# A change to a kernel

A Trainium2 kernel in Tile. Each change is traced through the code before it is run; then its result is given, and at the end why.

## The inputs

From the reference program:

~~~python
D_MODEL = 1024
BATCH = 1
SEQ = 256
DEPTH = 4
N_MIXERS = 3
N_META = 16
BLOCK = 128
FRONT_PAD = BLOCK - N_META
EPS = 1e-6
ROPE_THETA = 10000.0
A_HEADS = 16
A_KV = 4
A_HD = 64
A_WIN = 128
A_W = A_HEADS * A_HD
A_KVW = A_KV * A_HD
A_IN = A_W + 2 * A_KVW + A_W
B_HEADS = 8
B_DK = 128
B_DV = 256
B_CONV = 4
B_QK = B_HEADS * B_DK
B_W = B_HEADS * B_DV
B_SIZES = (B_QK, B_QK, B_W, B_HEADS, B_HEADS, B_W, B_W)
B_IN = sum(B_SIZES)
C_HEADS = 8
C_DK = 128
C_DV = 128
C_CHUNK = 64
C_K = C_HEADS * C_DK
C_W = C_HEADS * C_DV
C_SIZES = (C_K, C_K, C_W, C_W)
C_IN = sum(C_SIZES)
N_A = (DEPTH + 2) // 3
N_B = (DEPTH + 1) // 3
N_C = DEPTH // 3
DEPTH_2 = 2
HEAD_DIM = 64
N_HEADS_MOBA = 4
N_HEADS_FOX = 4
N_HEADS_MLA = 4
N_HEADS_DIL = 4
W_MOBA = N_HEADS_MOBA * HEAD_DIM
W_FOX = N_HEADS_FOX * HEAD_DIM
W_DIL = N_HEADS_DIL * HEAD_DIM
MOBA_BLOCK = 256
MOBA_TOPK = 3
MOBA_Q_CHUNK = 64
Q_BLOCK = 128
MLA_Q_RANK = 192
MLA_KV_RANK = 128
MLA_NOPE_DIM = 64
MLA_ROPE_DIM = 32
def setup_inputs(seed=0):
    out = dict(first_inputs(seed))
    for name, value in second_inputs(seed + 1).items():
        if name != "x":
            out[name + "_2"] = value
    return out
def setup_inputs(seed=0):
    import zlib
    import numpy as np
    out = dict(_drawn_inputs(seed))
    spreads = {}
    factors = {'a_q_gain': 4.284,
     'a_k_gain': 4.012,
     'a_sinks': 5.639,
     'b_conv_b': 3.737,
     'c_gamma': 8.0,
     'b_forget_2': 5.495,
     'g_mla_q_2': 8.0,
     'g_mla_kv_2': 7.887,
     'g_post_mix_2': 3.051,
     'g_pre_ffn_2': 2.691,
     'g_post_ffn_2': 3.953}
    for name, (base, spread) in spreads.items():
        noise = np.random.default_rng([zlib.crc32(name.encode()), seed]).standard_normal(out[name].shape)
        drawn = base * np.exp(spread * noise) if base else spread * noise
        out[name] = __import__('jax').numpy.asarray(drawn.astype(out[name].dtype))
    for name, factor in factors.items():
        out[name] = (out[name] * factor).astype(out[name].dtype)
    return out
~~~

## The kernel

This version passes the check below. Parts that the changes do not touch are left out, as marked.

~~~python
from contextlib import ExitStack
import numpy as np
import concourse.bass as bass
import concourse.tile as tile
from concourse import mybir
from concourse._compat import with_exitstack
F32 = mybir.dt.float32
F32R = mybir.dt.float32r
BF = mybir.dt.bfloat16
I32 = mybir.dt.int32
U8 = mybir.dt.uint8
AF = mybir.ActivationFunctionType
ALU = mybir.AluOpType
AX = mybir.AxisListType.X
P = 128
DM = 1024
KD = DM // P
NM = 16
S = 256
T = NM + S
EPS = 1e-6
# ... lines 22 to 30 stand in the diff
BANKS = ("mm", "s", "mm", "s", "mm", "t", "g")
THETA = 10000.0
WB = 4
WR = 5
PB = {"mm": 3, "s": 2, "t": 1, "g": 1, "a": 1}
BLOCKS = ((0, 16), (16, 144), (144, 272))
MT = "fi"
def _tile_order():
    seq = []
    for i in range(4):
        if i in (0, 3):
            seq += [(f"a{i}", KD, 2)] * 10 + [(f"ao{i}", 4, 4)] * 4
        elif i == 1:
            seq += [("bg", KD, 1)] + [("b", KD, 2)] * 32 + [("bo", 14, 1)] * 8 + [("bo", 2, 8)]
# ... lines 45 to 52 stand in the diff
def _cols(kt, nt):
    return kt * nt * P if kt else UPC
def _wtotal():
    return sum(P * _cols(kt, nt) for _, kt, nt in _tile_order())
class Cols:
    def __init__(self):
        self.n = 0
        self.at = {}
        self.size = {}
    def add(self, name, n):
        self.at[name] = self.n
        self.size[name] = n
        self.n += n
        return self
SM = Cols()
for _n, _c in (("ng", 32), ("gpm", 16), ("gqm", 16), ("gpf", 16), ("gqf", 16), ("aqg", 2), ("akg", 2),
               ("sink", 32), ("convw", 64), ("convb", 16), ("gb", 1), ("hg", 16), ("gam", 32), ("og", 8),
               ("bf", 2), ("gq", 4), ("gkv", 2)):
    SM.add(_n, _c)
CS = Cols()
for _n, _c in (("ident", 128), ("blk", 128), ("permH", 128), ("E", 32), ("cosA", T), ("sinA", T), ("sel0", 16),
               ("inv", 1), ("sgnH", 2), ("sgnM", 1), ("selM", 1), ("selN", 1),
               ("cm", T), ("permM", 128), ("ones192", 128), ("dilN", 384)):
    CS.add(_n, _c)
CB = Cols()
for _n, _c in (("identb", 128), ("A1", 144), ("A2", 256), ("causal", 128), ("dil", 256)):
    CB.add(_n, _c)
def _constants():
    c = np.zeros((P, CS.n), np.float32)
    cb = np.zeros((P, CB.n), np.float32)
    def put(name, a):
        if name in CB.at:
            cb[:, CB.at[name]:CB.at[name] + a.shape[1]] = a
        else:
            c[:, CS.at[name]:CS.at[name] + a.shape[1]] = a
    p = np.arange(P)
    put("ident", np.eye(P, dtype=np.float32))
    put("identb", np.eye(P, dtype=np.float32))
    put("blk", (p[:, None] // 64 == p[None] // 64).astype(np.float32))
    perm = np.zeros((P, P), np.float32)
    perm[(p // 64) * 64 + (p % 64 + 32) % 64, p] = 1.0
    put("permH", perm)
    pm = np.zeros((P, P), np.float32)
    for m in range(64, 96):
        pm[64 + (m - 64 + 16) % 32, m] = 1.0
    put("permM", pm)
    o = np.zeros((P, P), np.float32)
    o[:64] = 1.0
    put("ones192", o)
# ... lines 102 to 105 left out
    put("E", e.reshape(P, 32))
# ... lines 107 to 147 left out
    return c, (cb.view(np.uint32) >> 16).astype(np.uint16).view(np.int32), m.reshape(P, 8 * T).view(np.int32)
def _inv2pi_pieces():
    from fractions import Fraction
# ... lines 151 to 154 left out
    for _ in range(5):
# ... lines 156 to 163 left out
def kernel_body(ctx: ExitStack, tc: tile.TileContext, xt: bass.AP, pos: bass.AP, small: bass.AP,
# ... lines 165 to 177 left out
    HT = cp.tile([P, KD, T], F32, name="HT")
    for k in range(0, KD, 2):
# ... lines 180 to 210 left out
    seq = order or _tile_order()
    state = {"i": 0, "off": 0, "n": 0}
    SUB = 8
    def POOL(tag, n):
        return tag[0] == "a" and n >= 3 or tag[0] == "i" and n >= 3 or tag[:2] == "up" or tag[0] == "f" and n == 2
    class Chunk:
        def __init__(self, kt, n):
            self.kt = kt
            self.parts = []
        def hi(self, b):
            return self.parts[b // SUB][0][:, (b % SUB) * P:(b % SUB + 1) * P]
        def lo(self, b):
            return self.parts[b // SUB][1][:, (b % SUB) * P:(b % SUB + 1) * P]
    def chunk(tag):
        t, kt, nt = seq[state["i"]]
# ... lines 226 to 232 left out
        for c0 in range(0, n, SUB * P):
# ... lines 234 to 236 left out
            more = state["n"] in MORE and tag[0] in MT
            pool, x, bufs = (acc["pool"], "x", 2) if more else (wp, "w", WB)
# ... lines 239 to 244 left out
            eng = G if POOL(tag, state["n"]) and not more else V
            with ExitStack() as es:
                if more and "lo" in acc:
# ... lines 248 to 251 left out
            c.parts.append((hi, lo))
        return c
    def mm3(ps, c, b, xh, xl, first, last):
        PE.matmul(ps, c.hi(b), xh, start=first, stop=False)
        PE.matmul(ps, c.hi(b), xl, start=False, stop=False)
        PE.matmul(ps, c.lo(b), xh, start=False, stop=last)
    early = []
    def proj(c, m, X, t0, t1, k0=0, tag=None):
        ps = mx(tag or (early.pop(0) if early else "mm"))
# ... lines 261 to 264 left out
    def halves(c, m, X, t0, t1, k0=0):
        ps = mx(early.pop(0) if early else "mm")
        for k in range(c.kt):
            mm3(ps[:, :t1 - t0], c, m * c.kt + k, X[0][:, k0 + k, t0:t1], X[1][:, k0 + k, t0:t1], k == 0,
                k == c.kt - 1)
            if k == c.kt // 2 - 1:
                yield
        yield ps[:, :t1 - t0]
# ... lines 273 to 287 left out
    def spread(ps, r, col, cuts):
        done = 0
        for b, c0 in enumerate(cuts):
            PE.matmul(ps[:, done:c0 + P], r[:, col + b:col + b + 1].to_broadcast([P, P]),
                      K["ident"][:, done - c0:], start=True, stop=True)
            done = c0 + P
    CUT_T, CUT_S = (0, 128, 144), (0, 128)
    XH = cp.tile([P, KD, T], F32R, name="XH")
    XL = cp.tile([P, KD, T], F32R, name="XL")
    def mview(wk, n, w):
        return (wk.tile([P, n, w], F32R, name="MH", bufs=1), wk.tile([P, n, w], F32R, name="ML", bufs=1))
    def sum_squares(ps, k, src, wk, n, late=False, cuts=None):
        sq = wk.tile([P, n if late else T], F32, name="nsq", bufs=KD if late else 3)
        act(sq[:, :n], src, AF.Square)
        if late:
            acc["sq"] = acc["sq"] + [sq] if k else [sq]
            if k == KD - 1:
# ... lines 305 to 310 left out
        elif k < KD - 1:
# ... lines 312 to 317 left out
    def keep_warm(src, n):
        ps = mx("s")
        for _ in range(n):
            PE.matmul(ps[:, :P], ones, src[:, :P], start=True, stop=True)
    def sum_late(ps, k, src, wk):
# ... lines 323 to 329 left out
        elif k < KD - 1:
# ... lines 331 to 337 left out
    def norm_in(wk, g, gi, t0, upd=None, cuts=None):
        n = T - t0
        state["n"] = 0
        ps = mx("a")[:, :n]
# ... lines 342 to 344 left out
        with ExitStack() as es:
# ... lines 346 to 348 left out
            for k in range(KD):
# ... lines 350 to 357 left out
            if upd:
                lo(KD - 2)
                lo(KD - 1)
        if cuts:
            R = wk.tile([P, T], F32, name="R", bufs=1)
            rs = wk.tile([P, 3, len(cuts)], F32, name="rtok", bufs=1)
            V.tensor_scalar(rs[:, 0], ps[:, :len(cuts)], 1.0 / DM, EPS, op0=ALU.mult, op1=ALU.add)
# ... lines 365 to 370 left out
        V.tensor_scalar(Vv[:, t0:], ps, 1.0 / DM, EPS, op0=ALU.mult, op1=ALU.add)
        R = wk.tile([P, T], F32, name="R", bufs=1)
# ... lines 373 to 382 left out
    def split_scaled(M, k, sl, src, c):
        hi, lo = M[0][:, k, sl], M[1][:, k, sl]
        act(hi, src, AF.Copy, scale=c)
        V.scalar_tensor_tensor(lo, src, c, hi.bitcast(F32), op0=ALU.mult, op1=ALU.subtract)
    def layer_a(i, j):
# ... lines 388 to 390 left out
        with tc.tile_pool(name=f"A{i}", bufs=2, reuse_waits="tile") as wk:
# ... lines 392 to 396 left out
            M = mview(wk, 8, T)
            sc = [0]
            for hf in range(2):
# ... lines 400 to 430 left out
                vt = wk.tile([P, 3, P], F32, name="vt")
# ... lines 432 to 434 left out
                nc.scalar.copy(vt[:NM, 0, :], pt[:NM, :P])
                nc.scalar.copy(vt[:, 1:3, :], pt[:, P:3 * P].rearrange("p (a b) -> p a b", a=2))
# ... lines 437 to 469 left out
                if not last:
# ... lines 471 to 499 left out
                    for x in range(2):
                        PE.matmul(po[64 * x:64 * x + 64, :64], vt[:NM, 0, 64 * x:64 * x + 64],
                                  pT0[:NM, 64 * x:64 * x + 64], start=True, stop=True)
                    nc.scalar.copy(OS[:, 4 * hf:4 * hf + 4, 0:NM], po[:, :64].rearrange("p (h k) -> p h k", h=4))
                for bq in (1, 2):
# ... lines 505 to 546 left out
                    for x in range(2):
                        for y in range(2):
                            kk = NM if (bq == 1 and y == 0) else P
                            PE.matmul(po[64 * x:64 * x + 64, :], vt[:kk, bq - 1 + y, 64 * x:64 * x + 64],
                                      pT[:kk, y, x].rearrange("p n t -> p (n t)"), start=y == 0, stop=y == 1)
                    nc.scalar.copy(OS[:, 4 * hf:4 * hf + 4, qs], po.rearrange("p (h k) -> p h k", h=4))
            for n in range(8):
# ... lines 554 to 559 left out
                split_scaled(M, n, slice(q0, T), OS[:, n, q0:], 0.5)
            w_out(f"ao{i}", ((4, 4), (4, 4)), M, q0)
    def by_parts(tag, parts, M, q0, q1, take):
        k0 = 0
        for x, (kt, nt) in enumerate(parts):
            for n in range(KD):
                if n % nt == 0:
                    c = chunk(tag)
                assert c.kt == kt
                take(x, n, proj(c, n % nt, M, q0, q1, k0))
                yield
            k0 += kt
    def add_out(q0):
        def take(x, n, ps):
            V.tensor_add(HT[:, n, q0:], HT[:, n, q0:], ps)
        return take
    def w_out(tag, parts, M, q0):
        for _ in by_parts(tag, parts, M, q0, T, add_out(q0)):
            pass
    def layer_b():
        with tc.tile_pool(name="B", bufs=2, reuse_waits="tile") as wk:
            R, _ = norm_in(wk, "ng", 8, 0, cuts=CUT_T)
            M = mview(wk, 16, T)
# ... lines 583 to 621 left out
            for h in range(8):
# ... lines 623 to 655 left out
                vt = wk.tile([P, 3, 2, P], F32, name="vt")
                for n in range(2):
# ... lines 658 to 663 left out
                    nc.scalar.copy(vt[:NM, 0, n, :], pt[:NM, :P])
                    nc.scalar.copy(vt[:, 1:3, n, :], pt[:, P:3 * P].rearrange("p (a b) -> p a b", a=2))
# ... lines 666 to 693 left out
                for n in range(2):
                    pn = mx("a")
                    contract(pn, vt[:NM, 0, n], vt[:, 1, n], vt[:, 2, n])
# ... lines 697 to 710 left out
                for n in range(2):
# ... lines 712 to 716 left out
                    split_scaled(M, 2 * h + n, slice(0, T), n2[:, n], 0.25)
            w_out("bo", ((14, 1), (2, 8)), M, 0)
    def layer_c():
        with tc.tile_pool(name="C", bufs=2, reuse_waits="tile") as wk:
            R, _ = norm_in(wk, "ng", 16, 0, cuts=CUT_T)
            M = mview(wk, 8, T)
# ... lines 723 to 742 left out
            def nxt():
# ... lines 744 to 746 left out
                yield from halves(tiles["c"], (tiles["n"] - 1) % 2, (XH, XL), 0, T)
                while late and late[0][0] <= tiles["n"]:
                    late.pop(0)[1]()
            def steps_of(use):
                def run():
                    for ps in nxt():
                        if ps is None:
                            yield
                        else:
                            use(ps)
                    yield
                return run
            def make(h):
# ... lines 760 to 763 left out
                def f_(ps):
# ... lines 765 to 771 left out
                    PT = wk.tile([P, 400], F32, name="PT", bufs=4)
# ... lines 773 to 776 left out
                def v_(ps):
                    vr = wk.tile([P, T], F32, name="vr")
                    V.tensor_mul(vr, ps, R)
                    def turn():
                        vt = wk.tile([P, 3, P], F32, name="vt", bufs=4)
# ... lines 782 to 784 left out
                        nc.scalar.copy(vt[:NM, 0, :], pt[:NM, :P])
                        nc.scalar.copy(vt[:, 1:3, :], pt[:, P:3 * P].rearrange("p (a b) -> p a b", a=2))
                        s["vt"] = vt
# ... lines 788 to 818 left out
            def finish(hs):
# ... lines 820 to 832 left out
                def values(s):
                    vt, PT, pm = s["vt"], s["PT"], s["pm"]
                    po = mx("a")
                    PE.matmul(po[:, :T], vt[:NM, 0], pm[:NM], start=True, stop=False)
                    PE.matmul(po[:, 16:T], vt[:, 1], PT[:, 144:400], start=False, stop=False)
                    PE.matmul(po[:, 144:T], vt[:, 2], PT[:, 16:144], start=False, stop=True)
# ... lines 839 to 853 left out
                def out(s):
# ... lines 855 to 857 left out
                    split_scaled(M, s["h"], slice(0, T), s["o2"], 0.25)
# ... lines 859 to 864 left out
            def output():
                for x, _ in enumerate(by_parts("co", ((4, 4), (2, 8), (2, 8)), M, 0, T, add_out(0))):
                    if x < KD or x % 2:
                        yield
            outs = output()
            fill = [(todo[1], 16), (todo[2], 16), (todo[3][:6], 12), (todo[3][6:] + [lambda: outs], 16)]
            with tc.manual_schedule(engines={mybir.EngineType.PE}):
                for f in todo[0]:
                    for _ in f():
                        pass
                rest = []
                for p in range(4):
# ... lines 877 to 879 left out
                    more = (None for f in fill[p][0] for _ in f())
                    n = 0
                    for i, f in enumerate(steps):
                        f()
                        if rest and i % 2:
                            rest.pop(0)()
                        while n * len(steps) < fill[p][1] * (i + 1):
                            next(more, None)
                            n += 1
                    if p < 3:
                        for _ in more:
                            pass
                    rest = finish(pairs[p])
                for _ in outs:
# ... lines 894 to 915 left out
            for c in INV2PI:
                G.tensor_scalar(pr, src, c, None, op0=ALU.mult)
                frac(pr)
                if c == INV2PI[0]:
                    frac(pr)
                G.tensor_tensor(tr, tr, pr, op=ALU.add)
        frac(tr)
        def fold(x):
            G.tensor_scalar(pr, x, 0.5, None, op0=ALU.is_gt)
            G.tensor_tensor(x, x, pr, op=ALU.subtract)
            G.tensor_scalar(pr, x, -0.5, None, op0=ALU.is_lt)
            G.tensor_tensor(x, x, pr, op=ALU.add)
            G.tensor_scalar(x, x, 0.49999994, -0.49999994, op0=ALU.min, op1=ALU.max)
        cs_ = pi_.bitcast(F32)
        G.tensor_scalar(cs_, tr, 0.25, None, op0=ALU.add)
        frac(cs_)
        fold(cs_)
        fold(tr)
        rt["tmp"] = (cs_, tr)
    def rope_finish():
        cs_, tr = rt["tmp"]
        tp = 6.2831850
        act(cs_, cs_, AF.Sin, scale=tp)
        act(tr, tr, AF.Sin, scale=tp)
        for x in range(4):
            xs = slice(32 * x, 32 * x + 32)
            G.tensor_copy(rt["cosH"][xs], cs_[0:32])
            G.tensor_scalar(rt["sinH"][xs], tr[0:32], K["sgnH"][0:32, x % 2:x % 2 + 1], None, op0=ALU.mult)
        G.tensor_scalar(rt["sinM"], tr, K["sgnM"], None, op0=ALU.mult)
        G.tensor_scalar(rt["cosK"], cs_, K["selM"], None, op0=ALU.mult)
        G.tensor_scalar(rt["cosM"], rt["cosK"], K["selN"], None, op0=ALU.add)
    Y = cp.tile([P, KD, S], F32, name="Y")
    RP = cp.tile([P, 3, 2], F32, name="RP")
    def post_norm(wk, tag, M, g, gi, down=False, step=None):
        pss = mx("a")[:, :S]
        if down:
            for n in range(KD):
                ps = mx("mm")[:, :S]
                for x in range(2):
                    c = chunk(tag)
                    for k in range(11):
                        mm3(ps, c, k, M[0][:, 11 * x + k, :], M[1][:, 11 * x + k, :], x + k == 0,
                            x == 1 and k == 10)
                sum_late(pss, n, ps, wk)
                nc.scalar.copy(Y[:, n], ps)
        else:
            def take(x, n, ps):
                if x == 0:
# ... lines 964 to 972 stand in the diff
            V.scalar_tensor_tensor(RP[:, 0], pss[:, 2:4], 1.0 / DM, RP[:, 2], op0=ALU.mult, op1=ALU.add)
            rsqrt(RP[:, 1], RP[:, 2], RP[:, 0])
            acc["rs"] = mx("g")[:, :S]
            spread(acc["rs"], RP[:, 1], 0, CUT_S)
        def tile_(k, eng):
            V.scalar_tensor_tensor(Y[:, k], Y[:, k], smc(g, gi + k), acc["rs"], op0=ALU.mult, op1=ALU.mult)
            eng.tensor_tensor(HT[:, k, NM:], HT[:, k, NM:], Y[:, k], op=ALU.add)
        return begin, tile_
    class Flow:
        def __init__(self, start):
            self.t = self.now = self.n = 0
            self.due = []
            self.start = start
            self.turn = 0
        def later(self, units, fn):
            self.n += 1
            self.due.append((max(self.now, self.start) + units, self.n, fn))
        def in_turn(self, units, gap, fn):
            at = max(max(self.now, self.start) + units, self.turn)
            self.turn = at + gap
            self.n += 1
            self.due.append((at, self.n, fn))
        def unit(self, w=1):
            self.t += w
            while self.due and min(self.due)[0] <= self.t:
                x = min(self.due)
                self.due.remove(x)
# ... lines 1000 to 1008 stand in the diff
        with tc.tile_pool(name=f"M{l}", bufs=2, reuse_waits="tile") as wk:
            acc["pool"] = wk
            Rf, _ = norm_in(wk, "gpm", 8 * l, NM, upd, CUT_S if upd else None)
            R = Rf[:, NM:]
            M = mview(wk, 8, S)
            if "causal" not in K:
                load_consts(("permM", "ones192", "dilN"), "cl")
                if "identb" not in K:
# ... lines 1017 to 1022 stand in the diff
                if tiles["n"] % 2 == 0:
                    tiles["c"] = chunk(tg)
                tiles["n"] += 1
                for ps in halves(tiles["c"], (tiles["n"] - 1) % 2, X, NM, T):
                    if ps is not None:
                        use(ps)
                    yield 1
            def together(uses):
                cs = [chunk(tg) for _ in range(len(uses) // 2)]
                tiles["n"] = len(uses)
                ps = [mx(early.pop(0))[:, :S] for _ in uses]
                for k in range(KD):
                    for x in range(len(uses)):
                        mm3(ps[x], cs[x // 2], x % 2 * KD + k, X[0][:, k, NM:], X[1][:, k, NM:], k == 0, k == KD - 1)
                    yield len(uses) / 4
                for f, p in zip(uses, ps):
                    f(p)
            def W(name, w=S, bufs=2):
                return wk.tile([P, w], F32, name=name, bufs=bufs)
            def rope(src, cos, sin, perm, dst=None):
                pr = mx("g")
                PE.matmul(pr[:, :S], perm, src, start=True, stop=True)
                a, b = W("ra"), W("rb")
                V.tensor_mul(a, src, cos)
                V.tensor_mul(b, pr[:, :S], sin)
                if dst is not None:
                    V.tensor_add(dst, a, b)
                return a, b
            zc, zx, zk = (W(n, bufs=1) for n in ("zc", "zx", "zk"))
            lat = {}
            def lat_norm(name, parts, n):
                pss = mx("g")
                for y, (t, o, _) in enumerate(parts):
                    sq = wk.tile([P, S if upd else T], F32, name="nsq", bufs=KD if upd else 3)[:, :S]
                    act(sq, t, AF.Square)
                    PE.matmul(pss[:, :S], o, sq, start=y == 0, stop=y == len(parts) - 1)
                qv = W("qv", bufs=1)
                V.tensor_scalar(qv, pss[:, :S], 1.0 / n, EPS, op0=ALU.mult, op1=ALU.add)
                rs = W("rs", bufs=1)
                tmp = W("rtm")
                rsqrt(rs, tmp, qv)
                res = []
                for y, (t, _, g) in enumerate(parts):
                    u = W("lu")
                    V.scalar_tensor_tensor(u, t, g, rs, op0=ALU.mult, op1=ALU.mult)
                    hi = wk.tile([P, S], F32R, name=f"lh{n}{y}", bufs=1)
                    lo = wk.tile([P, S], F32R, name=f"ll{n}{y}", bufs=1)
                    nc.scalar.copy(hi, u)
# ... lines 1071 to 1098 left out
            def latents(q_):
                uses = [lambda ps, t=t: V.tensor_mul(t, ps, R) for t in (zc, zx, zk)]
                yield from together(uses + [q_])
                fl.later(D_LQ, lambda: lat_norm("q", [(zc, ones, smc("gq", 2 * l)),
                                                      (zx, K["ones192"], smc("gq", 2 * l + 1))], 192))
                fl.later(D_LK, lambda: lat_norm("k", [(zk, ones, smc("gkv", l))], 128))
                fl.later(D_FG, gates)
                fl.later(D_FG + D_FT, gates_turn)
            def value(ps, scaled, then):
                vr = W("vr")
                if scaled:
                    V.tensor_mul(vr, ps, R)
                else:
                    nc.scalar.copy(vr, ps)
                def turn():
                    vt = wk.tile([P, 2, P], F32, name="vt", bufs=3)
                    pt = mx("t")
                    for y in range(2):
                        PE.transpose(pt[:, y * P:(y + 1) * P], vr[:, y * P:(y + 1) * P], K["ident"])
                    nc.scalar.copy(vt, pt[:, :S].rearrange("p (a b) -> p a b", a=2))
                    then(vt)
                fl.later(D_VT, turn)
            def attend(kind, mt, p, qf, vt):
                pts = [wk.tile([P, 2, S], F32, name="pT0"), wk.tile([P, 2, P], F32, name="pT1")]
                def scores(b):
# ... lines 1124 to 1126 left out
                    qf(sv, b, nk)
                    if kind == "dil" and b == 1:
                        PE.matmul(sv, K["identb"], K["dil"][:, None, :].to_broadcast([P, 2, S]), start=False,
                                  stop=True)
                    else:
                        PE.matmul(sv[:, :, b * P:nk], K["identb"], K["causal"][:, None, :].to_broadcast([P, 2, P]),
                                  start=False, stop=True)
                    st = wk.tile([P, 6], F32, name="st", bufs=3)
                    nm, dn, rd = (st[:, 2 * x:2 * x + 2] for x in range(3))
                    if kind == "fox":
                        sb = wk.tile([P, 2, S], F32, name="sb", bufs=1)
                        for x in range(2):
                            h = 2 * p + x
                            tb = W("tb")
                            G.tensor_scalar(tb[:, :nk], nb[:, h, :nk], cumT[:, b, h:h + 1], None, op0=ALU.add)
                            V.tensor_tensor(sb[:, x, :nk], sv[:, x], tb[:, :nk], op=ALU.add)
                        sv = sb[:, :, :nk]
                    V.tensor_reduce(nm, sv, axis=AX, op=ALU.max, negate=True)
                    p_ = wk.tile([P, 2, S], F32, name="p_")
                    for x in range(2):
                        if kind == "dil":
                            act(p_[:, x, :nk], sv[:, x], AF.Exp, bias=nm[:, x:x + 1])
                            V.scalar_tensor_tensor(p_[:, x, :nk], p_[:, x, :nk], 1.0,
                                                   K["dilN"][:, P * b:P * b + nk], op0=ALU.mult, op1=ALU.mult,
                                                   accum_out=dn[:, x:x + 1])
                        else:
                            act(p_[:, x, :nk], sv[:, x], AF.Exp, bias=nm[:, x:x + 1], accum_out=dn[:, x:x + 1])
                    V.reciprocal(rd, dn)
                    for x in range(2):
                        V.tensor_scalar(p_[:, x, :nk], p_[:, x, :nk], rd[:, x:x + 1], None, op0=ALU.mult)
                    fl.later(D_PT, lambda: turn(b, p_))
                    if b == 0:
                        fl.later(D_ST, lambda: scores(1))
                def turn(b, p_):
                    pt = mx("t")
                    for y in range(b + 1):
                        for x in range(2):
                            PE.transpose(pt[:, (2 * y + x) * P:(2 * y + x + 1) * P], p_[:, x, y * P:(y + 1) * P],
                                         K["ident"])
                    ptv = pt.rearrange("p (y x t) -> p y x t", y=2, x=2)
                    nc.scalar.copy(pts[0][:, :, b * P:(b + 1) * P], ptv[:, 0])
                    if b == 1:
                        nc.scalar.copy(pts[1], ptv[:, 1])
                        fl.later(D_VA, values)
                def values():
                    po = mx("a")
                    for x in range(2):
                        xs = slice(64 * x, 64 * x + 64)
                        PE.matmul(po[xs, :S], vt[:, 0, xs], pts[0][:, x], start=True, stop=False)
                    for x in range(2):
                        xs = slice(64 * x, 64 * x + 64)
                        PE.matmul(po[xs, P:S], vt[:, 1, xs], pts[1][:, x], start=False, stop=True)
# ... lines 1179 to 1184 stand in the diff
                def q_(ps):
                    qr = W("qr", bufs=3)
                    V.scalar_tensor_tensor(qr, ps, 0.125, R, op0=ALU.mult, op1=ALU.mult)
                    if kind == "fox":
                        d["q"] = qr
                        return
                    d["q"] = W("q_", bufs=3)
                    fl.later(D_QT, lambda: rope(qr, rt["cosH"], rt["sinH"], K["permH"], d["q"]))
                def k_(ps):
                    kp = wk.tile([P, 2, S], F32, name="kp")
                    d["k"] = kp
                    G.memset(kp[64:128, 0, :], 0.0)
                    G.memset(kp[0:64, 1, :], 0.0)
                    if kind == "fox":
                        for x in range(2):
                            xs = slice(64 * x, 64 * x + 64)
                            V.tensor_mul(kp[xs, x, :], ps[xs], R[xs])
                        return
                    kr_ = W("krr")
                    V.tensor_mul(kr_, ps, R)
                    def turn():
                        a, b = rope(kr_, rt["cosH"], rt["sinH"], K["permH"])
                        for x in range(2):
                            xs = slice(64 * x, 64 * x + 64)
                            V.tensor_add(kp[xs, x, :], a[xs], b[xs])
                    fl.later(D_QT, turn)
                def qf(sv, b, nk):
                    PE.matmul(sv, d["q"][:, b * P:(b + 1) * P], d["k"][:, :, :nk], start=True, stop=False)
                if kind == "dil" and p == 0:
                    yield from latents(q_)
                else:
                    yield from tile_(q_)
                yield from tile_(k_)
                yield from tile_(lambda ps: value(ps, True, lambda vt: fl.in_turn(
                    D_SC, GAP, attend(kind, base + p, p, qf, vt))))
            def latent():
                kr = W("kr", bufs=1)
                rope(zx, rt["cosK"], rt["sinM"], K["permM"], kr)
                cu = chunk(f"up{l}")
                SCM = 96.0 ** -0.5
                ql, kl = Y[:, 0:4], Y[:, 4:8]
                cq, ck = lat["q"], lat["k"]
                for h in range(4):
                    ps = mx("mm")[:, :S]
                    for k in range(2):
                        mm3(ps, cu, 4 * k + h, cq[k][0], cq[k][1], k == 0, k == 1)
                    qs = W("qr", bufs=3)
                    act(qs, ps, AF.Copy, scale=SCM)
                    fl.later(D_QT, lambda qs=qs, h=h: rope(qs, rt["cosM"], rt["sinM"], K["permM"], ql[:, h]))
                    yield 0.5
                for h in range(4):
                    ps = mx("mm")[:, :S]
                    mm3(ps, cu, 8 + h, ck[0][0], ck[0][1], True, True)
                    V.tensor_add(kl[:, h], ps, kr)
                    yield 0.25
                for p in range(2):
                    ps = mx("mm")[:, :S]
                    mm3(ps, cu, 12 + p, ck[0][0], ck[0][1], True, True)
                    def qf(sv, b, nk, p=p):
# ... lines 1244 to 1270 stand in the diff
        with tc.tile_pool(name=f"F{l}", bufs=2, reuse_waits="tile") as wk:
            acc["pool"] = wk
            Rf, _ = norm_in(wk, "gpf", 8 * l, NM, upd, CUT_S)
            R = Rf[:, NM:]
            M = mview(wk, NFF, S)
            for n in range(NFF):
                c = chunk(f"f{l}")
                psg = proj(c, 0, X, NM, T, tag=BANKS[2 * n % 7])
                psu = proj(c, 1, X, NM, T, tag=BANKS[(2 * n + 1) % 7])
                gs = wk.tile([P, S], F32, name="gs")
                silu2(wk, gs, psg, R, "g")
                V.tensor_mul(gs, gs, R)
                V.tensor_mul(gs, gs, psu)
                split_scaled(M, n, slice(0, S), gs, 0.5)
            return post_norm(wk, f"d{l}", M, "gqf", 8 * l, down=True)
    upd = None
    for st in stages:
        if st == 0:
            layer_a(0, 0)
        elif st == "r":
            first_consts()
            with tc.tile_pool(name="rope", bufs=1) as rp:
                rope_tables(rp)
                rope_finish()
        elif st == 1:
            with tc.tile_pool(name="rope", bufs=1, reuse_waits="tile") as rp:
                layer_b()
                with tc.issue_after(rt["after"]):
                    rope_tables(rp)
                rope_finish()
        elif st == 2:
            layer_c()
        elif st == 3:
            layer_a(3, 1)
        elif st in (4, 6):
            upd = layer_mix((st - 4) // 2, upd)
        elif st in (5, 7):
            upd = layer_ffn((st - 5) // 2, upd)
    if upd:
        with tc.manual_schedule(engines=ENG):
            upd[0]()
            for k in range(KD):
                upd[1](k, V if k % 2 else G)
                nc.sync.dma_start(out[:, k, :], HT[:, k, T - out.shape[2]:])
    else:
        nc.sync.dma_start(out, HT[:, :, T - out.shape[2]:])
def _lay_out(a):
    f = {k: np.ascontiguousarray(v) for k, v in a.items()}
    r = np.arange
    def tiles(w, cols, nt):
# ... lines 1321 to 1323 left out
        w = w.reshape(kt, P, ntt, P)
        res = []
        for c in range(0, ntt, nt):
            res.append(np.ascontiguousarray(w[:, :, c:c + nt].transpose(1, 2, 0, 3)).reshape(-1))
        return res
    def by_parts(w, cut):
        res, k = [], 0
        for kt, nt in cut:
            res += tiles(w[k * P:(k + kt) * P], None, nt)
            k += kt
        return res
    parts = {}
# ... lines 1336 to 1338 left out
            for x in range(2):
                h = 8 * hf + 4 * x + n
                qcols.append(r(64 * h, 64 * h + 64))
    qcols = np.concatenate(qcols)
    zoff = 1024 + 512
    acol = []
    for hf in range(2):
        acol += [1024 + r(128 * hf, 128 * hf + 128), 1280 + r(128 * hf, 128 * hf + 128),
                 qcols[512 * hf:512 * hf + 512]]
    acol = np.concatenate(acol + [zoff + qcols])
    for i, j in ((0, 0), (3, 1)):
        parts[f"a{i}"] = tiles(f["a_w_in"][j], acol, 2)
        parts[f"ao{i}"] = by_parts(f["a_w_out"][j][qcols], ((4, 4), (4, 4)))
    bw = f["b_w_in"][0]
    gate = np.zeros((DM, P), np.float32)
    gate[:, 0:8] = bw[:, 4096:4104]
    gate[:, 32:40] = bw[:, 4104:4112]
    parts["bg"] = tiles(gate, None, 1)
    bcol = []
    for h in range(8):
        bcol += [r(128 * h, 128 * h + 128), 1024 + r(128 * h, 128 * h + 128), 2048 + r(256 * h, 256 * h + 256),
                 4112 + r(256 * h, 256 * h + 256), 6160 + r(256 * h, 256 * h + 256)]
    parts["b"] = tiles(bw, np.concatenate(bcol), 2)
    parts["bo"] = by_parts(f["b_w_out"][0], ((14, 1), (2, 8)))
    ctil = [(h, s) for h in range(6) for s in range(4)]
    ctil += [(h, s) for h in (6, 7) for s in range(3)] + [(6, 3), (7, 3)]
    ccol = np.concatenate([1024 * s + r(128 * h, 128 * h + 128) for h, s in ctil])
    parts["c"] = tiles(f["c_w_in"][0], ccol, 2)
    parts["co"] = by_parts(f["c_w_out"][0], ((4, 4), (2, 8), (2, 8)))
    for l in range(2):
        w = f["w_in_2"][l]
        x = np.zeros((DM, P), np.float32)
        x[:, 0:64] = w[:, 1540 + 128:1540 + 192]
        x[:, 64:96] = w[:, 1860:1892]
        x[:, 96:100] = w[:, 1536:1540]
        cols = [w[:, 1540:1668], x, w[:, 1732:1860]]
        for base in (1892, 768, 0):
            for p in range(2):
                for s in range(3):
                    o = base + 256 * s + 128 * p
                    cols.append(w[:, o:o + 128])
        parts[f"i{l}"] = tiles(np.concatenate(cols, 1), None, 2)
        qu = np.zeros((2, P, 4, P), np.float32)
        wq = f["w_mla_q_up_2"][l].reshape(192, 4, 96)
        qu[0, :, :, :96] = wq[:128]
        qu[1, :64, :, :96] = wq[128:]
        wk = f["w_mla_kv_up_2"][l].reshape(P, 4, 128)
        ku = np.zeros((P, 4, P), np.float32)
        ku[:, :, :64] = wk[:, :, :64]
# ... lines 1388 to 1394 stand in the diff
        parts[f"d{l}"] = [np.ascontiguousarray(d[x, :, :, n].transpose(1, 0, 2)).reshape(-1)
                          for n in range(KD) for x in range(2)]
    use = {k: 0 for k in parts}
    flat = []
    for tag, _, _ in _tile_order():
        flat.append(parts[tag][use[tag]])
        use[tag] += 1
    wts = np.concatenate(flat)
    xt = np.concatenate([f["meta"], f["x"][0]], 0).T.reshape(KD, P, T).transpose(1, 0, 2)
    s = np.zeros((P, SM.n), np.float32)
    def put(name, v):
        s[:, SM.at[name]:SM.at[name] + v.shape[1]] = v
    def feat(v):
        return v.reshape(-1, P).T
    put("ng", feat(f["norm_gain"]))
    put("gpm", feat(f["g_pre_mix_2"]))
    put("gqm", feat(f["g_post_mix_2"]))
    put("gpf", feat(f["g_pre_ffn_2"]))
    put("gqf", feat(f["g_post_ffn_2"]))
    put("aqg", np.concatenate([f["a_q_gain"]] * 2, 1).T)
    put("akg", np.concatenate([f["a_k_gain"]] * 2, 1).T)
    hord = np.array([8 * hf + 4 * x + n for hf in range(2) for n in range(4) for x in range(2)])
    put("sink", np.broadcast_to(f["a_sinks"][:, hord].reshape(1, 32), (P, 32)))
    put("convw", feat(f["b_conv_w"][0]))
    put("convb", feat(f["b_conv_b"][0]))
    gb = np.zeros((P, 1), np.float32)
    gb[0:8, 0] = f["b_gate_bias"][0, :8]
    gb[32:40, 0] = f["b_gate_bias"][0, 8:]
    put("gb", gb)
    put("hg", feat(f["b_h_gain"][0]))
    put("gam", f["c_gamma"].reshape(4, KD, P).transpose(2, 1, 0).reshape(P, 32))
    put("og", feat(f["c_o_gain"][0]))
    bf = np.zeros((P, 2), np.float32)
    bf[96:100] = f["b_forget_2"].T
    put("bf", bf)
    gq = np.zeros((P, 4), np.float32)
    for l in range(2):
        gq[:, 2 * l] = f["g_mla_q_2"][l, :128]
        gq[:64, 2 * l + 1] = f["g_mla_q_2"][l, 128:]
    put("gq", gq)
    put("gkv", f["g_mla_kv_2"].T)
    c, cb, cm = _constants()
    return {"xt": np.ascontiguousarray(xt), "pos": f["positions_2"], "small": s, "cst": c, "cstb": cb, "cstm": cm, "wts": wts}
_OUT_SHAPE = (P, KD, S)
def kernel(**inputs):
    import concourse.bacc as _bacc
    import concourse.tile as _tile
    from concourse import mybir as _mybir
    from concourse.bass_utils import run_bass_kernel_spmd as _run
# ... lines 1444 to 1455 left out
    return np.ascontiguousarray(got.transpose(2, 1, 0)).reshape(1, S, DM)
~~~

## The check

Each version is built for the chip and then run in the instruction-level simulator with its race detector on. The run must end, and the outputs must be finite and agree with the reference within bounds. A version can fail by a data race, a semaphore race, a deadlock, NaN or inf, wrong values, a read of memory that it has not written, or a refusal by the build. The simulator fills memory that was never written with NaN and refuses most reads of bytes that still belong to an earlier tile. Tile gives a tile its slot at its first write; tiles of one tag take their slots in the order in which the code first writes them, while other ready work may be reordered; a deadlock over slots is found when the kernel is built.

## Change 1, to the kernel above

~~~diff
--- before.py
+++ after.py
@@ -22,9 +22,9 @@
 NEG = -1e30
 NFF = 22
 LATE = 7
-MT = "f"
-D_LQ, D_LK, D_FG, D_FT = 1, 2, 3, 4
-D_QT, D_VT, D_SC, D_ST, D_PT, D_VA, GAP, START = 1.5, 1.5, 2, 1, 3, 1.5, 4, 12
+MT = "fi"
+D_LQ, D_LK, D_FG, D_FT = 7, 9, 3, 6
+D_QT, D_VT, D_SC, D_ST, D_PT, D_VA, GAP, START = 1.5, 1.5, 2, 1, 3, 1.5, 4, 13
 CH = (4, 0)
 MORE = (3,)
 HOLD = 3
@@ -45,8 +45,8 @@
         else:
             seq += [("c", KD, 2)] * 16 + [("co", 4, 4)] * 2 + [("co", 2, 8)] * 2
     for l in range(2):
-        seq += [(f"i{l}", KD, 2)] * 5 + [(f"up{l}", 0, 0)] + [(f"i{l}", KD, 2)] * 5 + [(f"i{l}", KD, 1)]
-        seq += [(f"o{l}", 6, 2)] * 4 + [(f"o{l}", 2, 8)] + [(f"f{l}", KD, 2)] * NFF
+        seq += [(f"i{l}", KD, 2)] * 8 + [(f"up{l}", 0, 0)] + [(f"i{l}", KD, 2)] * 2 + [(f"i{l}", KD, 1)]
+        seq += [(f"o{l}", 4, 4)] * 2 + [(f"o{l}", 2, 8)] * 2 + [(f"f{l}", KD, 2)] * NFF
         seq += [(f"d{l}", 11, 1)] * 16
     return seq
 UPC = 2 * 512 + 768
@@ -964,9 +964,10 @@
                     nc.scalar.copy(Y[:, n], ps)
                 else:
                     V.tensor_add(Y[:, n], Y[:, n], ps)
+                if x == 2:
                     sum_late(pss, n, Y[:, n], wk)
                 step(x, n)
-            for _ in by_parts(tag, ((6, 2), (2, 8)), M, 0, S, take):
+            for _ in by_parts(tag, ((4, 4), (2, 8), (2, 8)), M, 0, S, take):
                 pass
         def begin():
             V.tensor_scalar(RP[:, 2], pss[:, :2], 1.0 / DM, EPS, op0=ALU.mult, op1=ALU.add)
@@ -1000,9 +1001,6 @@
                 self.now = x[0]
                 x[2]()
             self.now = self.t
-        def rest(self):
-            while self.due:
-                self.unit()
     def layer_mix(l, upd):
         tg = f"i{l}"
         X = (XH, XL)
@@ -1017,6 +1015,7 @@
                     load_masks(("identb",), "cd")
                 load_masks(("causal", "dil"), "cb")
             tiles = {"n": 0, "c": None}
+            done = set()
             early[:] = ["mm", "mm", "mm", "s", "s", "t"]
             fl = Flow(START)
             def tile_(use):
@@ -1179,6 +1178,7 @@
                     hi, lo = M[0][:, mt, :], M[1][:, mt, :]
                     nc.scalar.copy(hi, po[:, :S])
                     V.tensor_sub(lo, po[:, :S], hi.bitcast(F32))
+                    done.add(mt)
                 return lambda: scores(0)
             def heads(kind, base, p):
                 d = {}
@@ -1244,27 +1244,29 @@
                         for x in range(2):
                             PE.matmul(sv[:, x], ql[:, 2 * p + x, b * P:(b + 1) * P], kl[:, 2 * p + x, :nk], start=x == 0,
                                       stop=False)
-                    value(ps, False, lambda vt, p=p, qf=qf: fl.in_turn(D_SC, GAP, attend("mla", 2 + p, p, qf, vt)))
+                    value(ps, False, lambda vt, p=p, qf=qf: fl.in_turn(D_SC, GAP, attend("mla", 4 + p, p, qf, vt)))
                     yield 0.25
             def units():
                 for p in range(2):
                     yield from heads("dil", 0, p)
-                more = heads("fox", 4, 0)
+                for p in range(2):
+                    yield from heads("fox", 2, p)
+                more = heads("moba", 6, 0)
                 for _ in range(2):
                     yield next(more)
                 yield from latent()
                 yield from more
-                yield from heads("fox", 4, 1)
-                for p in range(2):
-                    yield from heads("moba", 6, p)
+                yield from heads("moba", 6, 1)
             with tc.manual_schedule(engines={mybir.EngineType.PE}):
                 for w in units():
                     fl.unit(w)
+                while not done.issuperset(range(4)):
+                    fl.unit(0.5)
                 def step(x, n):
-                    if x == 0:
-                        fl.unit(1.5)
-                    if n == KD - 1:
-                        fl.rest()
+                    if x < 2:
+                        fl.unit(1 - x / 2)
+                    while n == KD - 1 and not done.issuperset(range(4, (6, 8, 8)[x])):
+                        fl.unit(0.5)
                 return post_norm(wk, f"o{l}", M, "gqm", 8 * l, step=step)
     def layer_ffn(l, upd):
         X = (XH, XL)
@@ -1388,7 +1390,7 @@
         vu = np.ascontiguousarray(wk[:, :, 64:])
         parts[f"up{l}"] = [np.concatenate([qu.transpose(1, 0, 2, 3).reshape(P, 1024), ku.reshape(P, 512),
                                            vu.reshape(P, 256)], 1).reshape(-1)]
-        parts[f"o{l}"] = by_parts(f["w_out_2"][l].reshape(4, 256, DM)[[3, 2, 1, 0]].reshape(DM, DM), ((6, 2), (2, 8)))
+        parts[f"o{l}"] = by_parts(f["w_out_2"][l].reshape(4, 256, DM)[[3, 1, 2, 0]].reshape(DM, DM), ((4, 4), (2, 8), (2, 8)))
         gu = np.stack([f["w_gate_2"][l].reshape(DM, NFF, P), f["w_up_2"][l].reshape(DM, NFF, P)], 2)
         parts[f"f{l}"] = tiles(gu.reshape(DM, 2 * NFF * P), None, 2)
         d = f["w_down_2"][l].reshape(2, 11, P, KD, P)
~~~

### Trace

1. Hunks in order.
- Constants: `MT`, `D_LQ, D_LK, D_FG, D_FT` = 7, 9, 3, 6, and `START` = 13.
- `_tile_order`: `i{l}` becomes 8 + up + 2 + 1 chunks; `o{l}` becomes two (4,4) and two (2,8).
- `take`: `sum_late` runs at `x == 2`; `by_parts` gets three parts. It touches `Y`, `pss` (tag "a") and `M`.
- `Flow.rest` is removed.
- A `done` set is created, and `values` does `done.add(mt)`.
- The mla `mt` becomes 4+p. `units` becomes dil, fox, moba q, latent, moba. There is a wait loop and a new `step`.
- `_lay_out`: row order `[3, 1, 2, 0]` and a new cut.

2. `MT`. Does line 25 turning "f" into "fi" put a new "x" tile in each mix layer? A later module line, printed after `BLOCKS`, already sets `MT = "fi"` and overrides line 25 in both versions. The edit is inert, so no space changes.

3. Weight stream. The tiles are 3 latents plus 6 heads groups × 3 = 21. `together` takes chunks 1-2 (tiles 0-3). dil covers tiles 4-8, which are k, v, q, k, v, since the first q is in `together`. fox covers 9-14 and moba 0 q is tile 15, the second half of chunk 8. `tile_` yields twice, so `for _ in range(2): yield next(more)` consumes exactly tile 15. Then `chunk(f"up{l}")` meets sequence entry 9, which is up. Tiles 16-17 and 18-19 are two pairs, and tile 20 is the (KD,1) chunk with `m = 0`. The column bases 1892, 768, 0 keep dil, fox, moba order. The counts match.

4. Output weights. 512 rows at nt=4 give 2 chunks, and 256 rows at nt=8 give 1, twice; `_tile_order` says the same. The total is 32+16+16 = 64 blocks, against 48+16 = 64 before. Rows: the old `[3,2,1,0]` paired with mt dil 0-1, mla 2-3, fox 4-5, moba 6-7. The new `[3,1,2,0]` gives dil, fox, mla, moba, paired with `heads("fox", 2, p)`, mla `4 + p` and moba 6. They are consistent.

5. Clock, first trips. `together` yields 1 eight times, so t=8. Due from `max(8,13)`: dil0 rope 14.5, gates 16, lat q 20, lat k 22, gates_turn 22. The dil0 v turn is at 14.5 and its scores at 16.5 and 17.5. Its turns are at 19.5 and 20.5, and values at 22. dil1 v is used at 17, with turn 18.5, scores 20.5 and 21.5, and values at 26.
Does `latent` read `lat["q"]` before it exists? `latent` begins at t=32, and the norms were issued at 20 and 22. Closed.
Do fox scores read `nb`/`cumT` before the gates? fox0 v is used at 23, turned at 24.5 and scored at 26.5, after gates_turn at 22. The gate body is left out. It now precedes the latent norms; the printed lines show its input `zx` written by `together`, and `lat_norm` only reads `zx`.

6. Middle trips. fox0: scores 26.5 and 27.5, turns 29.5 and 30.5, values 32. fox1: v used at 29, turn 30.5, scores 32.5 and 33.5, values 38. Latent runs from 32 to 35.5, with ropes h0..h3 at 33.5, 34, 34.5 and 35. mla values calls at 35 and 35.25 turn at 36.5 and 36.75. mla0 scores at 38.5 and 39.5, values 44. mla1 scores at 42.5 and 43.5, values 48.
moba0: k used at 36.5, v at 38.5, turn 40, scores 46.5 and 47.5, values 52. moba1: q used at 40.5, k at 42.5, v at 44.5, turn 46, scores 50.5 and 51.5, values 56. `units` ends at t=45.5.

7. Slots, since PE stays in code order and could lock up.
- "vt", 3 bufs: turns at 14.5, 18.5, 24.5, 30.5, 36.5, 36.75, 40, 46; releases at 22, 26, 32, 38, 44, 48, 52, 56. The fourth (30.5) follows release 22; the fifth (36.5) 26; the sixth (36.75) 32; the seventh (40) 38; the eighth (46) 44. Each is free in PE order.
- "kp", 2 bufs: writes at 9, 15, 21, 27, 36.5, 42.5; last readers at 17.5, 21.5, 27.5, 33.5. Third 21 > 17.5, fourth 27 > 21.5, fifth 36.5 > 27.5, sixth 42.5 > 33.5. Free.
- "qr", 3 bufs: around t=32-33 fox1's qr lives to 33.5 while qs0, qs1, qs2 are written. One qs write can wait for the fox1 scores(1) or rope h0, both at 33.5. Does PE get there? The h2 matmul needs a third "mm" bank; PB gives "mm" 3, and h0's bank frees with qs0, which takes fox0's slot. The PE reaches 33.5 before the fourth matmul, which needs only h0's bank. No cycle.
- "pT0"/"pT1", 2 bufs: attends begin at least 4 apart and values come 5.5 after scores(0); the one after next first writes at +11. Free.
- "q_", 3 bufs, has only four users: dil0, dil1, moba0, moba1. dil0 is long gone by moba1.

8. Does `post_norm` overwrite `ql`/`kl`? These live in `Y[:, 0:4]` and `Y[:, 4:8]`, and `nc.scalar.copy(Y[:, n], ps)` runs at x=0. The last mla scores are issued at 43.5, before 45.5. The code order is read, then write, so Tile orders it as a WAR. Closed.

9. `M` read before written? Part x=0 reads M 0-3: the values of dil and fox are at 22, 26, 32 and 38, so the wait loop exits at once. x=0 steps take 1 each, to 53.5, and values 48 and 52 run. At n=7 the set has 4 and 5. Part x=1 reads `k0=4`, M 4-5. Its steps of 0.5 reach 57.5, covering values 56, and the n=7 loop demands 4-7. Part x=2 reads 6-7, already done. At x=2 `range(4, 8)` holds, so the loop is idle. None spins forever, since every pending attend ends in `done.add`.

10. Bank "a" has one buffer, shared by `pss` and each `po`. Could `pss` be written while a `po` is still to come? `sum_late` runs only at x=2, after the last `values` at 56. `pss` gets its slot at that first write, so it follows every `po`. Accumulation into `Y` is now copy, add, add, with the square sum after the final add.

11. Removal of `rest`: after 56 no due item remains, as ropes, norms and gates all fell earlier. The `early` list is popped four times by `together`, then "s" by k and "t" by v. Both are released before the first event at 14.5, so `START` = 13 suits.

12. Weighing. No fault was found. The riskiest access is the x=0 copy into `Y` over mla's `ql`/`kl`, closed by mla1 scores at 43.5 before `units` ends at 45.5. The single "a" bank is next, closed by the `while n == KD - 1` line at x=1. The unseen gate body leaves a small doubt. The forecast is a pass.

Verdict before the run: it passes the check (chance of passing: 90 in 100).

### Result

The version passed the check.

## Why change 1 passed

A near version read memory that it had not written, or went out of bounds:

~~~text
RuntimeError: Attempt to read data for sbuf tensor MH_9722 (id: 1323) accessed memory that's potentially conflicting with
  - MH_5622 (line 298, id: 769)
  - OS_8066 (line 395, id: 1102)
~~~

From that version to this one (the hunks that bear on the fault; one other is left out):

~~~diff
--- before.py
+++ after.py
@@ -47,5 +47,5 @@
     for l in range(2):
         seq += [(f"i{l}", KD, 2)] * 8 + [(f"up{l}", 0, 0)] + [(f"i{l}", KD, 2)] * 2 + [(f"i{l}", KD, 1)]
-        seq += [(f"o{l}", 6, 2)] * 4 + [(f"o{l}", 2, 8)] + [(f"f{l}", KD, 2)] * NFF
+        seq += [(f"o{l}", 4, 4)] * 2 + [(f"o{l}", 2, 8)] * 2 + [(f"f{l}", KD, 2)] * NFF
         seq += [(f"d{l}", 11, 1)] * 16
     return seq
@@ -965,7 +965,8 @@
                 else:
                     V.tensor_add(Y[:, n], Y[:, n], ps)
+                if x == 2:
                     sum_late(pss, n, Y[:, n], wk)
                 step(x, n)
-            for _ in by_parts(tag, ((6, 2), (2, 8)), M, 0, S, take):
+            for _ in by_parts(tag, ((4, 4), (2, 8), (2, 8)), M, 0, S, take):
                 pass
         def begin():
@@ -1018,4 +1016,5 @@
                 load_masks(("causal", "dil"), "cb")
             tiles = {"n": 0, "c": None}
+            done = set()
             early[:] = ["mm", "mm", "mm", "s", "s", "t"]
             fl = Flow(START)
@@ -1180,4 +1179,5 @@
                     nc.scalar.copy(hi, po[:, :S])
                     V.tensor_sub(lo, po[:, :S], hi.bitcast(F32))
+                    done.add(mt)
                 return lambda: scores(0)
             def heads(kind, base, p):
@@ -1245,5 +1245,5 @@
                             PE.matmul(sv[:, x], ql[:, 2 * p + x, b * P:(b + 1) * P], kl[:, 2 * p + x, :nk], start=x == 0,
                                       stop=False)
-                    value(ps, False, lambda vt, p=p, qf=qf: fl.in_turn(D_SC, GAP, attend("mla", 2 + p, p, qf, vt)))
+                    value(ps, False, lambda vt, p=p, qf=qf: fl.in_turn(D_SC, GAP, attend("mla", 4 + p, p, qf, vt)))
                     yield 0.25
             def units():
@@ -1251,5 +1251,5 @@
                     yield from heads("dil", 0, p)
                 for p in range(2):
-                    yield from heads("fox", 4, p)
+                    yield from heads("fox", 2, p)
                 more = heads("moba", 6, 0)
                 for _ in range(2):
@@ -1261,9 +1261,11 @@
                 for w in units():
                     fl.unit(w)
+                while not done.issuperset(range(4)):
+                    fl.unit(0.5)
                 def step(x, n):
-                    if x == 0:
-                        fl.unit(1.5)
-                    if n == KD - 1:
-                        fl.rest()
+                    if x < 2:
+                        fl.unit(1 - x / 2)
+                    while n == KD - 1 and not done.issuperset(range(4, (6, 8, 8)[x])):
+                        fl.unit(0.5)
                 return post_norm(wk, f"o{l}", M, "gqm", 8 * l, step=step)
     def layer_ffn(l, upd):
@@ -1389,5 +1391,5 @@
         parts[f"up{l}"] = [np.concatenate([qu.transpose(1, 0, 2, 3).reshape(P, 1024), ku.reshape(P, 512),
                                            vu.reshape(P, 256)], 1).reshape(-1)]
-        parts[f"o{l}"] = by_parts(f["w_out_2"][l].reshape(4, 256, DM)[[3, 2, 1, 0]].reshape(DM, DM), ((6, 2), (2, 8)))
+        parts[f"o{l}"] = by_parts(f["w_out_2"][l].reshape(4, 256, DM)[[3, 1, 2, 0]].reshape(DM, DM), ((4, 4), (2, 8), (2, 8)))
         gu = np.stack([f["w_gate_2"][l].reshape(DM, NFF, P), f["w_up_2"][l].reshape(DM, NFF, P)], 2)
         parts[f"f{l}"] = tiles(gu.reshape(DM, 2 * NFF * P), None, 2)
~~~

The place most easily broken is the first output projection, whose matmuls read slots of `M` that the attention `values` write. Tile orders a read only after writes already traced, so `values` must precede `proj` in code order.

In the near version the first part is `(6, 2)`, so its `n = 0` projection reads M 0 to 5. With `2 + p`, mla owns M 2 and 3. `units` ends at t = 45.5, but mla1 scores at 42.5 and its `values` come at 48. M[3] is therefore read before it is written, while the bytes still carry `MH_5622` and `OS_8066`. The message names the `MH` tile; slot 3 as the culprit is worked out from the code. `fl.rest()` there ran only after `n == KD - 1`, protecting the second part alone.

This version puts fox in M 2 and 3 (values at 32 and 38) and mla in 4 and 5, and cuts the first part to `(4, 4)`. `while not done.issuperset(range(4))` guards part 0, and the `step` loop guards parts 1 and 2; at the times counted here every guard is already satisfied when it is reached, so the new slots, cut and `fl.unit` steps do the work. `w_out_2` is reordered to match.

The opening kernel had `(6, 2)` and mla at 2 and 3 safely: latent ran inside the first fox group, so the last of M 0 to 5 (fox1) was written at 44, before 45.5. The deciding rule, on reads of an earlier tile's bytes, comes from the stated check and the message.

On a chip. No chip run of this version is shown, and a pass in the simulator leaves that open.

The trace in hindsight. The forecast was right. Step 9 decided it: part 0 reads M 0-3, written by 38, and values 48, 52 and 56 fall before the parts that read them; recounting from `later` and `in_turn` gives the same times. Step 12 ranked the `Y` copy over `ql`/`kl` as riskiest, yet the near run broke on `M`, which step 9 had closed. Step 5 rested partly on the left-out gate body; the pass shows it does no harm on the simulated run. The pass also settles the "qr", "vt" and "kp" slot doubts of step 7 for the build.

To carry over. When heads are reordered under a delayed-work queue, compute when each slot's last write is issued and compare it with the first projection part that reads that slot. Change the part cut, slot numbers and weight rows together.
